# A change to a kernel

A Trainium2 kernel in Tile. Each change is traced through the code before it is run; then its result is given, and at the end why.

## The inputs

From the reference program:

~~~python
D_MODEL = 1024
BATCH = 1
SEQ = 1024
DEPTH = 2
CHUNK = 64
EPS = 1e-6
D_CONV = D_MODEL // 2
N_CONV_GROUPS = 4
CONV_WIDTH = 31
D_POOL = D_MODEL // 2
POOL_WINDOWS = (2, 4, 8, 16)
N_POOL_GROUPS = len(POOL_WINDOWS)
POOL_GROUP = D_POOL // N_POOL_GROUPS
HG_HEADS = 8
HG_DK = D_MODEL // HG_HEADS
HG_DV = HG_DK
D_HG = HG_HEADS * HG_DK
D_FF = -(-8 * D_MODEL // (3 * 256)) * 256
N_EVEN = (DEPTH + 1) // 2
N_ODD = DEPTH // 2
kernel_name = "hybrid_conformer_pool_hgrn2_trunk"
_drawn_inputs = setup_inputs
def setup_inputs(seed: int = 0) -> dict:
    key = jax.random.key(seed)
    ks = jax.random.split(key, 20)
    nrm = lambda k, shape, s: jax.random.normal(k, shape, jnp.float32) * s
    gain = lambda k, shape: 1.0 + 0.05 * jax.random.normal(k, shape, jnp.float32)
    d_in0 = 2 * D_CONV + D_POOL
    return {
        "x": jax.random.normal(ks[0], (BATCH, SEQ, D_MODEL), jnp.float32),
        "norm_mix_g": gain(ks[1], (DEPTH, D_MODEL)),
        "norm_ffn_g": gain(ks[2], (DEPTH, D_MODEL)),
        "final_g": gain(ks[3], (D_MODEL,)),
        "cp_w_in": nrm(ks[4], (N_EVEN, D_MODEL, d_in0), D_MODEL ** -0.5),
        "cp_dw_w": nrm(ks[5], (N_EVEN, CONV_WIDTH, D_CONV), CONV_WIDTH ** -0.5),
        "cp_dw_b": nrm(ks[6], (N_EVEN, D_CONV), 0.01),
        "cp_ln_g": gain(ks[7], (N_EVEN, D_CONV)),
        "cp_ln_b": nrm(ks[8], (N_EVEN, D_CONV), 0.01),
        "cp_pool_w": nrm(ks[9], (N_EVEN, N_POOL_GROUPS, POOL_GROUP, POOL_GROUP), POOL_GROUP ** -0.5),
        "cp_pool_scale": gain(ks[10], (N_EVEN, D_POOL)),
        "cp_w_out": nrm(ks[11], (N_EVEN, D_CONV + D_POOL, D_MODEL), (D_CONV + D_POOL) ** -0.5),
        "hg_w_in": nrm(ks[12], (N_ODD, D_MODEL, 4 * D_HG), D_MODEL ** -0.5),
        "hg_lb_logits": nrm(ks[13], (DEPTH, D_HG), 0.1),
        "hg_gn_g": gain(ks[14], (N_ODD, D_HG)),
        "hg_w_out": nrm(ks[15], (N_ODD, D_HG, D_MODEL), D_HG ** -0.5),
        "ffn_w1": nrm(ks[16], (DEPTH, D_MODEL, D_FF), D_MODEL ** -0.5),
        "ffn_w3": nrm(ks[17], (DEPTH, D_MODEL, D_FF), D_MODEL ** -0.5),
        "ffn_w2": nrm(ks[18], (DEPTH, D_FF, D_MODEL), D_FF ** -0.5),
    }
def setup_inputs(seed=0):
    import zlib
    import numpy as np
    out = dict(_drawn_inputs(seed))
    spreads = {}
    factors = {'cp_dw_b': 4.37, 'cp_ln_b': 8.0, 'hg_gn_g': 2.713}
    for name, (base, spread) in spreads.items():
        noise = np.random.default_rng([zlib.crc32(name.encode()), seed]).standard_normal(out[name].shape)
        drawn = base * np.exp(spread * noise) if base else spread * noise
        out[name] = __import__('jax').numpy.asarray(drawn.astype(out[name].dtype))
    for name, factor in factors.items():
        out[name] = (out[name] * factor).astype(out[name].dtype)
    return out
~~~

## The kernel

This version passes the check below. Parts that the changes do not touch are left out, as marked.

~~~python
from contextlib import ExitStack, nullcontext
import numpy as np
import concourse.bass as bass
import concourse.tile as tile
from concourse import mybir
from concourse._compat import with_exitstack
F32 = mybir.dt.float32
F32R = mybir.dt.float32r
I32 = mybir.dt.int32
U8 = mybir.dt.uint8
AF = mybir.ActivationFunctionType
ALU = mybir.AluOpType
AX = mybir.AxisListType
P = 128
T = 1024
D = 1024
KT = D // P
H = 512
NH = T // H
DCONV = 512
CW = 31
NC4 = DCONV // P
PAD = 32
DFF = 2816
NJ = DFF // P
HEADS = 8
EPS = 1e-6
PH = 4
PG = P // PH
PT = T // PH
PS = (CW - 2 + PH) // PH + 1
RSQRT_MAGIC = float(0x5F3759DF)
R_MIX, R_FFN, R_DWB, R_LNG, R_LNB, R_PSC, R_GN, R_LB, R_FIN, R_END = 0, 16, 32, 36, 40, 44, 48, 56, 72, 80
@with_exitstack
def trunk(ctx: ExitStack, tc: tile.TileContext, a, out):
    nc = tc.nc
    PSUM = bass.MemoryType.PSUM
    const = ctx.enter_context(tc.tile_pool(name="const", bufs=1))
    hpool = ctx.enter_context(tc.tile_pool(name="hpool", bufs=1))
    actp = ctx.enter_context(tc.tile_pool(name="actp", bufs=1))
    psg = ctx.enter_context(tc.tile_pool(name="psg", bufs=4, space=PSUM))
    psm = ctx.enter_context(tc.tile_pool(name="psm", bufs=4, space=PSUM))
    nacc = ctx.enter_context(tc.tile_pool(name="nacc", bufs=3))
    wpool = ctx.enter_context(tc.tile_pool(name="wpool", bufs=1))
    NACT, NRAW, NSPLIT = 48, 2, 3
    HI = 1_000_000
    def gbank(name):
        return psg.tile([P, H], F32, tag="g", name=name)
    def mbank(name):
        return psm.tile([P, H], F32, tag="m", name=name)
    def act(name):
        return actp.tile([P, H], F32R, tag="act", name=name, bufs=NACT)
    def f32(t):
        return t.bitcast(F32)
    ident = const.tile([P, P], F32, name="ident")
    prow = actp.tile([P, H], F32, tag="act", name="prow", bufs=NACT)[:R_END, :P]
    dwrow = actp.tile([P, H], F32, tag="act", name="dwrow", bufs=NACT)[:CW * NC4, :P]
    masks = const.tile([P, 9, 64], U8, name="masks")
    with tc.high_priority(offset=2 * HI):
        nc.scalar.dma_start(out=ident, in_=a["c_ident"])
        nc.scalar.dma_start(out=prow, in_=a["params"])
        nc.scalar.dma_start(out=dwrow, in_=a["cp_dw_w"][0].rearrange("j (c p) -> (j c) p", p=P))
    ones = const.tile([P, P], F32, name="ones")
    nc.vector.memset(ones, 1.0)
    ones_r = const.tile([P, P], F32R, name="ones_r")
    nc.vector.tensor_copy(ones_r, ones)
    prm = const.tile([P, R_END], F32, name="prm")
    dww = const.tile([P, CW, NC4], F32, name="dww")
    lb = const.tile([P, HEADS], F32, name="lb")
    oml = const.tile([P, HEADS], F32, name="oml")
    def setup_params():
        pt = mbank("pt_prm")
        nc.tensor.transpose(pt[:, :R_END], prow, ident[:R_END, :R_END])
        nc.vector.tensor_copy(prm, pt[:, :R_END])
    def setup_taps():
        pw = mbank("pt_dww")
        nc.tensor.transpose(pw[:, :CW * NC4], dwrow, ident[:CW * NC4, :CW * NC4])
        nc.vector.tensor_copy(dww.rearrange("p j c -> p (j c)"), pw[:, :CW * NC4])
    def setup_lower_bounds():
        l0, l1 = prm[:, R_LB:R_LB + 8], prm[:, R_LB + 8:R_LB + 16]
        e = const.tile([P, 2, HEADS], F32, name="lb_e")
        m = const.tile([P, HEADS], F32, name="lb_m")
        nc.vector.tensor_tensor(m, l0, l1, ALU.max)
        nc.vector.tensor_tensor(e[:, 0], l0, m, ALU.subtract)
        nc.vector.tensor_tensor(e[:, 1], l1, m, ALU.subtract)
        nc.scalar.activation(e, e, AF.Exp)
        nc.vector.tensor_tensor(m, e[:, 0], e[:, 1], ALU.add)
        nc.vector.reciprocal(m, m)
        nc.vector.tensor_tensor(e[:, 0], e[:, 0], m, ALU.mult)
        nc.vector.tensor_tensor(e[:, 1], e[:, 1], m, ALU.mult)
        nc.vector.tensor_tensor(m, e[:, 0], e[:, 1], ALU.add)
        nc.vector.tensor_tensor(lb, m, e[:, 0], ALU.subtract)
        nc.vector.tensor_scalar(oml, lb, -1.0, 1.0, ALU.mult, ALU.add)
    small = ctx.enter_context(tc.tile_pool(name="small", bufs=4))
    def rsqrt(v, n, name):
        y = small.tile([P, 8], F32, tag="rs_y", name=f"y_{name}")[:, :n]
        t = small.tile([P, 8], F32, tag="rs_t", name=f"t_{name}")[:, :n]
        nc.vector.tensor_scalar(y.bitcast(I32), v.bitcast(I32), -0.5, RSQRT_MAGIC, ALU.mult, ALU.add)
        for _ in range(3):
            nc.vector.scalar_tensor_tensor(t, y, -0.5, y, ALU.mult, ALU.mult)
            nc.vector.tensor_tensor(t, t, v, ALU.mult)
            nc.vector.scalar_tensor_tensor(y, t, 1.5, y, ALU.add, ALU.mult)
        return y
    def mean_rsqrt(ss, n, count, name):
        v = small.tile([P, 8], F32, tag="rs_v", name=f"v_{name}")[:, :n]
        nc.vector.tensor_scalar(v, ss, 1.0 / count, EPS, ALU.mult, ALU.add)
        return rsqrt(v, n, name)
    uid = [0]
    def load(src, shape, leng=None):
        uid[0] += 1
        i, n = uid[0], shape[0] * shape[1]
        raw = wpool.tile([P, 1024], F32, tag="wraw", name=f"wr{i}", bufs=NRAW)[:, :n]
        wh = wpool.tile([P, 1024], F32R, tag="wh", name=f"wh{i}", bufs=NSPLIT)[:, :n]
        wl = wpool.tile([P, 1024], F32R, tag="wl", name=f"wl{i}", bufs=NSPLIT)[:, :n]
        nc.sync.dma_start(out=raw.rearrange("p (a b) -> p a b", a=shape[0]), in_=src)
        nc.scalar.copy(wh, raw)
        (leng or nc.vector).tensor_tensor(wl, raw, f32(wh), ALU.subtract)
        v = lambda t: t.rearrange("p (a b) -> p a b", a=shape[0])
        return v(wh), v(wl)
    def cols(w, m0, nm=1, k0=0, nk=None):
        nk = nk or w.shape[0] // P
        return w[k0 * P:(k0 + nk) * P, m0 * P:(m0 + nm) * P].rearrange("(a p) b -> p a b", p=P), (nk, nm * P)
    last_product = []
    def gemm_steps(ps, w, mo, xs, start=True, stop=True, ks=None):
        wh, wl = w
        ks = list(ks if ks is not None else range(len(xs)))
        for i, k in enumerate(ks):
            xh, xl = xs[k]
            lh, ll = wh[:, k, mo * P:(mo + 1) * P], wl[:, k, mo * P:(mo + 1) * P]
            with tc.issue_after(last_product[0]) if i == 0 and last_product else nullcontext():
                nc.tensor.matmul(ps, lh, xh, start=start and i == 0, stop=False)
            nc.tensor.matmul(ps, lh, xl, start=False, stop=False)
            mm = nc.tensor.matmul(ps, ll, xh, start=False, stop=stop and i == len(ks) - 1)
            yield
        last_product[:] = [mm.ins]
    def gemm(*args, **kw):
        for _ in gemm_steps(*args, **kw):
            pass
    def split(src, name, scale=None, leng=None):
        hi, lo = act(f"{name}h"), act(f"{name}l")
        if scale is None:
            nc.scalar.copy(hi, src)
            (leng or nc.vector).tensor_tensor(lo, src, f32(hi), ALU.subtract)
        else:
            nc.scalar.activation(hi, src, AF.Copy, scale=scale)
            nc.vector.scalar_tensor_tensor(lo, src, scale, f32(hi), ALU.mult, ALU.subtract)
        return hi, lo
    hT = [[hpool.tile([P, H], F32, tag=f"h{k}_{hf}", name=f"h{k}_{hf}") for hf in range(NH)] for k in range(KT)]
    def staged(name):
        return actp.tile([P, H], F32, tag="act", name=name, bufs=NACT)
    def temp(name):
        return nacc.tile([P, H], F32, tag="tmp", name=name)
    def broadcast(y, name, bank=mbank):
        yh = small.tile([P, 4], F32R, tag="bc_h", name=f"yh_{name}")
        yl = small.tile([P, 4], F32, tag="bc_l", name=f"yl_{name}")
        nc.vector.tensor_copy(yh, y)
        nc.vector.tensor_tensor(yl, y, f32(yh), ALU.subtract)
        bc = bank(f"bc_{name}")
        for i, v in enumerate((f32(yh), yl)):
            dg = temp(f"dg{i}_{name}").bitcast(F32R)
            nc.vector.tensor_tensor(dg.rearrange("p (t q) -> p t q", q=P), ident.unsqueeze(1).to_broadcast([P, 4, P]),
                                    v.unsqueeze(2).to_broadcast([P, 4, P]), ALU.mult)
            nc.tensor.matmul(bc, ones_r, dg, start=i == 0, stop=i == 1)
        return bc
    class Norm:
        def __init__(self, name, grow, last=False):
            self.name, self.grow, self.last = name, grow, last
            self.acc, self.n = [None] * NH, [0] * NH
            self.xs = [[None] * KT for _ in range(NH)]
        def gather(self, k, hf):
            g = prm[:, self.grow + k:self.grow + k + 1]
            if self.n[hf] == 0:
                self.acc[hf] = nacc.tile([P, H], F32, tag="nacc", name=f"nacc_{self.name}{hf}", bufs=2)
                nc.scalar.activation(self.acc[hf], hT[k][hf], AF.Square)
            else:
                sq = temp(f"sq_{self.name}{k}_{hf}")
                nc.scalar.activation(sq, hT[k][hf], AF.Square)
                (nc.vector if self.last else nc.gpsimd).tensor_tensor(self.acc[hf], self.acc[hf], sq, ALU.add)
            self.n[hf] += 1
            if self.last:
                nc.scalar.activation(hT[k][hf], hT[k][hf], AF.Copy, scale=g)
            else:
                self.xs[hf][k] = split(hT[k][hf], f"hn_{self.name}{k}_{hf}", scale=g)
        def rstd(self, hf):
            ps = mbank(f"ss_{self.name}{hf}")
            for t in range(4):
                nc.tensor.matmul(ps[:, t:t + 1], self.acc[hf][:, t * P:(t + 1) * P], ones[:, 0:1], start=True, stop=True)
            return mean_rsqrt(ps[:, :4], 4, D, f"{self.name}{hf}")
        def rows(self, hf, y):
            ps = broadcast(y, f"{self.name}{hf}")
            bc = nacc.tile([P, H], F32, tag="nacc", name=f"bcs_{self.name}{hf}", bufs=2)
            nc.scalar.copy(bc, ps)
            return bc
    def add_residual(k, hf, ps):
        nc.vector.tensor_tensor(hT[k][hf], hT[k][hf], ps, ALU.add)
    def layer0_mixer(norm_next):
        with tc.tile_pool(name="m0", bufs=2, reuse_waits="tile") as pool:
            xs = [[None] * KT for _ in range(NH)]
            rs, ys = [None] * NH, [None] * NH
            def load_x(hf):
                xt = []
                for t in range(4):
                    xt.append([staged(f"x{hf}_{t}_{i}") for i in range(2)])
                    for i in range(2):
                        nc.sync.dma_start(out=xt[t][i], in_=a["x"][0, hf * H + t * P:hf * H + (t + 1) * P, i * H:(i + 1) * H])
                return xt
            def squares(hf, xt):
                v = small.tile([P, 8], F32, tag="x_ss", name=f"x_ss{hf}", bufs=2)
                for t in range(4):
                    for i in range(2):
                        nc.scalar.activation(temp(f"xq{hf}_{t}_{i}"), xt[t][i], AF.Square,
                                             accum_out=v[:, 4 * i + t:4 * i + t + 1])
                return v
            def row_norms(hf, v):
                nc.vector.tensor_tensor(v[:, :4], v[:, :4], v[:, 4:], ALU.add)
                ys[hf] = mean_rsqrt(v[:, :4], 4, D, f"x{hf}")
                ps = broadcast(ys[hf], f"x{hf}")
                rs[hf] = nacc.tile([P, H], F32, tag="nacc", name=f"bcs_x{hf}", bufs=2)
                nc.scalar.copy(rs[hf], ps)
            def transpose_in(hf, xt, k, bank=mbank):
                ps = bank(f"xT{hf}_{k}")
                for t in range(4):
                    o = k % 4 * P
                    nc.tensor.transpose(ps[:, t * P:(t + 1) * P], xt[t][k // 4][:, o:o + P], ident)
                return ps
            def keep(hf, k, ps):
                xs[hf][k] = split(ps, f"hn0_{k}_{hf}", scale=prm[:, R_MIX + k:R_MIX + k + 1])
            def hold(hf, k, ps):
                if k % 2:
                    nc.vector.tensor_copy(hT[k][hf], ps)
                else:
                    nc.scalar.copy(hT[k][hf], ps)
            ats = [None] * NC4
            def glu_tile(c):
                if c < NC4 - 1:
                    at = pool.tile([P, PAD + T], F32, tag="a", name=f"a{c}", bufs=2)
                    nc.gpsimd.memset(at[:, :PAD], 0.0)
                else:
                    at = [staged(f"a{c}_{i}") for i in range(2)]
                ats[c] = at
                return at
            def glu(at, c, wv, wg, halves=range(NH)):
                pvs = []
                for hf in halves:
# ... lines 245 to 247 left out
                for hf, pv in zip(halves, pvs):
# ... lines 249 to 252 left out
                    nc.scalar.activation(sg, sg, AF.Sigmoid)
                    if c < NC4 - 1:
                        o = at[:, PAD + hf * H:PAD + (hf + 1) * H]
                        nc.vector.tensor_tensor(o, pv, rs[hf], ALU.mult)
                        nc.vector.tensor_tensor(o, o, sg, ALU.mult)
                        continue
                    v = temp(f"av{c}_{hf}s")
                    nc.vector.tensor_tensor(v, pv, rs[hf], ALU.mult)
                    v, sg = (x.rearrange("p (t r) -> p t r", r=PH) for x in (v, sg))
                    for i in range(2):
                        o = at[i].rearrange("p (r t) -> p t r", r=2)[:, hf * PT // 2:(hf + 1) * PT // 2, :]
                        nc.vector.tensor_tensor(o, v[:, :, 2 * i:2 * i + 2], sg[:, :, 2 * i:2 * i + 2], ALU.mult)
            w_in = a["cp_w_in"][0]
            w_out = a["cp_w_out"][0]
            with tc.high_priority(offset=2 * HI):
                x0 = load_x(0)
                setup_params()
                setup_taps()
                wv = load(*cols(w_in, 0), leng=nc.gpsimd)
                at = glu_tile(0)
                v0 = squares(0, x0)
                pend = [(0, k, transpose_in(0, x0, k, gbank if 3 < k < 7 else mbank)) for k in range(KT)]
                for p in pend:
                    keep(*p)
                wg = load(*cols(w_in, 4), leng=nc.gpsimd)
                x1 = load_x(1)
                for p in pend:
                    hold(*p)
                for k in range(KT):
                    ps = transpose_in(1, x1, k)
                    keep(1, k, ps)
# ... lines 284 to 293 left out
            band = pool.tile([P, 2, NC4, P], F32, name="band", bufs=1)
            nc.sync.dma_start(out=band, in_=a["c_band"].rearrange("p (b g t) -> p b g t", b=2, t=P))
            bprev = pool.tile([P, NC4, 16], F32, name="bprev", bufs=1)
            nc.sync.dma_start(out=bprev, in_=a["c_bprev"].rearrange("p (g t) -> p g t", t=16))
            yc = [pool.tile([P, T], F32, tag=f"y{c}", name=f"y{c}", bufs=1) for c in range(NC4)]
            ybuf = [[y[:, hf * H:(hf + 1) * H] for hf in range(NH)] for y in yc]
            def tap(at, j, t0, n):
                o = PAD - CW + 1 + j + t0
                return at[:, o:o + n]
            def conv(c, t0, n):
                acc, at = yc[c][:, t0:t0 + n], ats[c]
                for j in range(CW):
                    if j == 0:
                        nc.vector.tensor_scalar(acc, tap(at, j, t0, n), dww[:, j, c:c + 1],
                                                prm[:, R_DWB + c:R_DWB + c + 1], ALU.mult, ALU.add)
                    else:
                        nc.vector.scalar_tensor_tensor(acc, tap(at, j, t0, n), dww[:, j, c:c + 1], acc,
                                                       ALU.mult, ALU.add)
            traw = pool.tile([P, PH * PS * PH], F32, name="traw", bufs=1)
            nc.sync.dma_start(out=traw, in_=a["conv_taps"])
            taps = [pool.tile([P, PH * PS * PH], F32, name=f"taps{z}", bufs=1) for z in "hl"]
            nc.scalar.copy(taps[0].bitcast(F32R), traw)
            nc.vector.tensor_tensor(taps[1], traw, taps[0], ALU.subtract)
            diag = pool.tile([P, PG], F32, name="diag", bufs=1)
# ... lines 318 to 334 left out
            def conv_blocks(i, n):
                uid[0] += 1
                w = []
                for t, z in zip(taps, "hl"):
                    m = wpool.tile([P, 1024], F32R, tag=f"w{z}", name=f"cw{z}{i}", bufs=NSPLIT)[:, :n * P]
                    nc.gpsimd.tensor_tensor(
                        m.rearrange("p (a b) -> p a b", b=PG), diag.unsqueeze(1).to_broadcast([P, n * PH, PG]),
                        t[:, i * PH:(i + n) * PH].unsqueeze(2).to_broadcast([P, n * PH, PG]), ALU.mult)
                    w.append(m.rearrange("p (a b) -> p a b", b=P))
                return w
# ... lines 345 to 372 left out
            def project_a(c):
                with tc.high_priority(offset=HI):
                    wv, wg = load(*cols(w_in, c)), load(*cols(w_in, 4 + c))
                    glu(glu_tile(c), c, wv, wg)
# ... lines 377 to 381 left out
            with tc.high_priority(offset=HI):
# ... lines 383 to 385 left out
                def project_u(g, hf):
                    if hf == 0:
                        wu = load(*cols(w_in, 8 + g))
                        wp = pool.tile([P, P], F32, tag="wp", name=f"wp{g}", bufs=2)
                        nc.sync.dma_start(out=wp, in_=a["cp_pool_w"][0, g])
                        us["w"] = wu, wp
                    wu, wp = us["w"]
                    pu = gbank(f"u{g}_{hf}")
                    gemm(pu, wu, 0, xs[hf])
                    u = temp(f"u{g}_{hf}")
                    nc.scalar.copy(u, pu)
                    us[g, hf] = u, wp
                def map_u(g, hf):
                    u, wp = us[g, hf]
                    ps = mbank(f"uw{g}_{hf}")
                    for t in range(4):
                        nc.tensor.matmul(ps[:, t * P:(t + 1) * P], u[:, t * P:(t + 1) * P], wp, start=True, stop=True)
                    v = staged(f"v{g}_{hf}")
                    for t in range(4):
                        nc.scalar.activation(v[:, t * P:(t + 1) * P], ps[:, t * P:(t + 1) * P], AF.Copy,
                                             scale=ys[hf][:, t:t + 1])
                    vs[g, hf] = v
                def mean_u(g, hf):
                    v = vs[g, hf]
                    ps = mbank(f"um{g}_{hf}")
                    for t in range(4):
                        first = hf == 0 and t == 0
                        o = ps[:, t * P:(t + 1) * P]
                        nc.tensor.matmul(o, v[:, t * P:(t + 1) * P], band[:, 0 if first else 1, g], start=True, stop=first)
                        if not first:
                            pv = v[:, (t - 1) * P:t * P] if t else vs[g, 0][:, 3 * P:]
                            nc.tensor.matmul(o[:, :16], pv, bprev[:, g], start=False, stop=True)
                    ps_[hf][g] = split(ps, f"p{g}_{hf}", scale=prm[:, R_PSC + g:R_PSC + g + 1])
# ... lines 419 to 439 left out
            for hf in range(NH):
# ... lines 441 to 444 left out
                with tc.high_priority(offset=HI + HI // 2):
# ... lines 446 to 460 left out
                    bc = broadcast(y, f"ln{hf}")
                    for c in range(NC4):
                        t = temp(f"ly{hf}_{c}")
                        nc.vector.tensor_tensor(t, ybuf[c][hf], bc, ALU.mult)
                        nc.scalar.activation(t, t, AF.Silu, scale=prm[:, R_LNG + c:R_LNG + c + 1],
                                             bias=prm[:, R_LNB + c:R_LNB + c + 1])
                        as_[hf][c] = split(t, f"a{c}_{hf}")
            for hf in range(NH):
                for m2 in range(4):
                    wo = load(*cols(w_out, 2 * m2, 2, 0, 4))
                    for mo in range(2):
                        po = gbank(f"oa{m2}_{mo}_{hf}")
                        gemm(po, wo, mo, as_[hf])
                        add_residual(2 * m2 + mo, hf, po)
                        norm_next.gather(2 * m2 + mo, hf)
            setup_lower_bounds()
    BLOCKS = [2, 4, 4, 4, 4, 4]
    def ffn(layer, norm, norm_next, done=None):
        w1, w3, w2 = a["ffn_w1"][layer], a["ffn_w3"][layer], a["ffn_w2"][layer]
        nm = f"f{layer}"
        xs = norm.xs
        rs = [None] * NH
        j0 = 0
        for b, nb in enumerate(BLOCKS):
            hid = [[None] * nb for _ in range(NH)]
            for j in range(j0, j0 + nb):
                u1, u3 = load(*cols(w1, j)), load(*cols(w3, j))
                for hf in range(NH):
                    p1, p3 = gbank(f"{nm}p1_{j}_{hf}"), gbank(f"{nm}p3_{j}_{hf}")
                    gemm(p1, u1, 0, xs[hf])
                    if j == 0:
                        y = norm.rstd(hf)
                    gemm(p3, u3, 0, xs[hf])
                    if j == 0:
                        rs[hf] = norm.rows(hf, y)
                    s, u = temp(f"{nm}s{j}_{hf}"), temp(f"{nm}u{j}_{hf}")
                    nc.vector.tensor_tensor(s, p1, rs[hf], ALU.mult)
                    nc.scalar.activation(s, s, AF.Silu)
                    nc.vector.tensor_tensor(u, p3, rs[hf], ALU.mult)
                    nc.vector.tensor_tensor(s, s, u, ALU.mult)
                    hid[hf][j - j0] = split(s, f"{nm}g{j}_{hf}")
            last = b == len(BLOCKS) - 1
            per = 8 // nb
            def down(mg, hf, w):
                for mo in range(per):
                    po = gbank(f"{nm}o{b}_{mg}_{mo}_{hf}")
                    gemm(po, w, mo, hid[hf])
                    add_residual(mg + mo, hf, po)
                    if last:
                        norm_next.gather(mg + mo, hf)
            for halves in ([0], [1]) if last else (range(NH),):
                for mg in range(0, KT, per):
                    w = load(*cols(w2, mg, per, j0, nb))
                    for hf in halves:
                        down(mg, hf, w)
                if last and done is not None:
                    done(halves[0])
            j0 += nb
    def hgrn(pool, norm, norm_next):
        w_in, w_out = a["hg_w_in"][0], a["hg_w_out"][0]
        xs = norm.xs
        rs, ys = [None] * NH, [None] * NH
        state = [None] * HEADS
        def tl(tag, name, bufs):
            return pool.tile([P, H], F32, tag=tag, name=name, bufs=bufs)
        BEFORE = {0: 7, 2: 4, 4: 5, 6: 3, "k": 2, "S": 2, "o": 1, "T": 8}
        OUT_AT = {3: ([0, 1],), 7: ([2, 3], [4, 5])}
        def project(hd, tiles):
            F, Q, K, G, V = tiles
            pf = [None] * NH
            def forget(hf):
                if hd == 0:
                    rs[hf] = norm.rows(hf, ys[hf])
                f = tl("F", f"F{hd}_{hf}", 2)
                nc.vector.tensor_tensor(f, pf[hf], rs[hf], ALU.mult)
                nc.scalar.activation(f, f, AF.Sigmoid)
                nc.vector.tensor_scalar(f, f, oml[:, hd:hd + 1], lb[:, hd:hd + 1], ALU.mult, ALU.add)
                k = tl("K", f"K{hd}_{hf}", 2)
                nc.vector.tensor_scalar(k, f, -1.0, 1.0, ALU.mult, ALU.add)
                F[hf], K[hf] = f, k
            w = load(*cols(w_in, 8 + hd))
            for hf in range(NH):
                pf[hf] = gbank(f"pf{hd}_{hf}")
                yield from gemm_steps(pf[hf], w, 0, xs[hf])
                if hd == 0:
                    ys[hf] = norm.rstd(hf)
                    if hf:
                        forget(0)
                else:
                    forget(hf)
            w = load(*cols(w_in, hd))
            for hf in range(NH):
                ps = gbank(f"pq{hd}_{hf}")
                yield from gemm_steps(ps, w, 0, xs[hf])
                if hd == 0 and hf == 0:
                    forget(1)
                Q[hf] = tl("Q", f"Q{hd}_{hf}", 2)
                nc.vector.tensor_tensor(Q[hf], ps, rs[hf], ALU.mult)
            w = load(*cols(w_in, 16 + hd))
            for hf in range(NH):
                ps = gbank(f"pi{hd}_{hf}")
                yield from gemm_steps(ps, w, 0, xs[hf])
                vt = temp(f"VT{hd}_{hf}")
                nc.scalar.copy(vt, ps)
                pv = mbank(f"pV{hd}_{hf}")
                for c in range(4):
                    nc.tensor.transpose(pv[:, c * P:(c + 1) * P], vt[:, c * P:(c + 1) * P], ident)
                V[hf] = tl("V", f"V{hd}_{hf}", 3)
                for c in range(4):
                    nc.scalar.activation(V[hf][:, c * P:(c + 1) * P], pv[:, c * P:(c + 1) * P], AF.Copy,
                                         scale=ys[hf][:, c:c + 1])
            w = load(*cols(w_in, 24 + hd))
            for hf in range(NH):
                ps = gbank(f"pg{hd}_{hf}")
                yield from gemm_steps(ps, w, 0, xs[hf])
                G[hf] = tl("G", f"G{hd}_{hf}", 2)
                nc.vector.tensor_tensor(G[hf], ps, rs[hf], ALU.mult)
                sg = temp(f"sg{hd}_{hf}")
                nc.scalar.activation(sg, G[hf], AF.Sigmoid)
                nc.vector.tensor_tensor(G[hf], G[hf], sg, ALU.mult)
        def recur(hd, hf, late, F, Q, K, G, V):
            nm = f"{hd}_{hf}"
            ch = [slice(c * P, (c + 1) * P) for c in range(4)]
            pd = mbank(f"pd{nm}")
            for c in range(4):
                nc.tensor.matmul(pd[:, ch[c]], K[:, ch[c]], Q[:, ch[c]], start=True, stop=True)
            S = tl("S", f"S{nm}", 1)
            nc.vector.tensor_tensor(S.rearrange("p (c q) -> p c q", q=P), pd.rearrange("p (c q) -> p c q", q=P),
                                    ident.unsqueeze(1).to_broadcast([P, 4, P]), ALU.mult)
            nc.vector.tensor_tensor(Q, Q, F, ALU.mult)
            tot = F
            for lv in range(0, 6, 2):
# ... lines 593 to 596 left out
                M = pool.tile([P, 3, H // 2], F32, tag="M", name=f"M{nm}_{lv}", bufs=1)
                m1 = M[:, 1].rearrange("p (b two n) -> p b two n", two=2, n=n)
                def mult(o, x, i):
                    nc.vector.tensor_tensor(o, x, t4[:, :, i:i + 1].to_broadcast([P, nb, x.shape[2]]), ALU.mult)
# ... lines 601 to 617 left out
                u2 = small.tile([P, 2 * nb], F32, tag=f"tot{lv}", name=f"tot{nm}_{lv}", bufs=1)
                nc.vector.tensor_tensor(u2, t2[:, :, 0], t2[:, :, 1], ALU.mult)
                u2 = u2.rearrange("p (b two) -> p b two", two=2)
                nt = small.tile([P, nb], F32, tag=f"tot{lv + 1}", name=f"tot{nm}_{lv + 1}", bufs=1)
# ... lines 622 to 638 left out
            for c in range(4):
                nc.tensor.matmul(pl[:64, c * 64:(c + 1) * 64], kv[:, c, 0, :], qv[:, c, 1, :], start=True, stop=True)
            nc.scalar.copy(sv[:64, :, 1, :], pl[:64, :256].rearrange("p (c n) -> p c n", n=64))
            nc.vector.tensor_tensor(qv[:, :, 1, :], qv[:, :, 1, :], tv[:, :, 0:1].to_broadcast([P, 4, 64]), ALU.mult)
            nc.vector.tensor_tensor(kv[:, :, 0, :], kv[:, :, 0, :], tv[:, :, 1:2].to_broadcast([P, 4, 64]), ALU.mult)
            nt = small.tile([P, 4], F32, tag="tot6", name=f"tot{nm}_6", bufs=2)
            nc.vector.tensor_tensor(nt, tv[:, :, 0], tv[:, :, 1], ALU.mult)
            tot = nt
            yield BEFORE["k"]
            pk = mbank(f"pk{nm}")
            for c in range(4):
                nc.tensor.transpose(pk[:, ch[c]], K[:, ch[c]], ident)
            kt = temp(f"KT{nm}")
            nc.scalar.copy(kt, pk)
            yield BEFORE["S"]
            pS = mbank(f"pS{nm}")
            nst = 4 if hf == 0 else 3
            for c in range(nst):
                nc.tensor.matmul(pS[:, ch[c]], kt[:, ch[c]], V[:, ch[c]], start=True, stop=True)
            st = tl("st", f"st{nm}", 2)
            before = [state[hd]]
            for c in range(nst):
                if before[-1] is None:
                    nc.vector.tensor_copy(st[:, ch[c]], pS[:, ch[c]])
                else:
                    nc.vector.scalar_tensor_tensor(st[:, ch[c]], before[-1], tot[:, c:c + 1], pS[:, ch[c]],
                                                   ALU.mult, ALU.add)
                before.append(st[:, ch[c]])
            state[hd] = before[-1]
            yield BEFORE["o"]
            po = mbank(f"po{nm}")
            for c in range(4):
                s0 = before[c]
                nc.tensor.matmul(po[:, ch[c]], S[:, ch[c]], V[:, ch[c]], start=True, stop=s0 is None)
                if s0 is not None:
                    nc.tensor.matmul(po[:, ch[c]], Q[:, ch[c]], s0, start=False, stop=True)
            sq = temp(f"osq{nm}")
            nc.scalar.activation(sq, po, AF.Square)
            ss = small.tile([P, 4], F32, tag="oss", name=f"oss{nm}", bufs=2)
            nc.vector.tensor_reduce(ss, sq.rearrange("p (c q) -> p c q", q=P), AX.X, ALU.add)
            y = mean_rsqrt(ss, 4, P, f"o{nm}")
            on = temp(f"on{nm}")
            nc.vector.tensor_tensor(on.rearrange("p (c q) -> p c q", q=P), po.rearrange("p (c q) -> p c q", q=P),
                                    y.unsqueeze(2).to_broadcast([P, 4, P]), ALU.mult)
            def gate():
                pT = mbank(f"poT{nm}")
                for c in range(4):
                    nc.tensor.transpose(pT[:, ch[c]], on[:, ch[c]], ident)
                og = temp(f"og{nm}")
                nc.vector.scalar_tensor_tensor(og, pT, prm[:, R_GN + hd:R_GN + hd + 1], G, ALU.mult, ALU.mult)
                ogs[hf][hd] = split(og, f"og{nm}")
            late.append(gate)
        ogs = [[None] * HEADS for _ in range(NH)]
        def project_out(hds, halves, final=False):
            n = len(hds)
            per = 8 // n
            for mg in range(0, KT, per):
                w = load(*cols(w_out, mg, per, hds[0], n))
                for mo in range(per):
                    for hf in halves:
                        po = gbank(f"ho{hds[0]}_{mg}_{mo}_{hf}")
                        yield from gemm_steps(po, w, mo, [ogs[hf][h] for h in hds])
                        add_residual(mg + mo, hf, po)
                        if final:
                            norm_next.gather(mg + mo, hf)
        def new_tiles():
            return [[None] * NH for _ in range(5)]
        def filler(hd, tiles):
            if hd + 1 < HEADS:
                yield from project(hd + 1, tiles)
            for hds in OUT_AT.get(hd, ()):
                yield from project_out(hds, range(NH))
        pr = new_tiles()
        for _ in project(0, pr):
            pass
        for hd in range(HEADS):
            nxt = new_tiles()
            fill = filler(hd, nxt)
            late, due = [], []
            def advance(n):
                for _ in range(n):
                    next(fill, None)
                    for d in list(due):
                        d[0] -= 1
                        if d[0] <= 0:
                            due.remove(d)
                            d[1]()
            for hf in range(NH):
                for n in recur(hd, hf, late, *(x[hf] for x in pr)):
                    advance(n)
                due += [[BEFORE["T"], g] for g in late]
                late.clear()
            while due:
                advance(1)
            for _ in fill:
                pass
            pr = nxt
        for hf in range(NH):
            for _ in project_out([6, 7], [hf], True):
                pass
    def finish(pool, norm, hf):
        y = norm.rstd(hf)
        for t in range(4):
            ob = pool.tile([P, D], F32, tag="ob", name=f"ob{hf}_{t}", bufs=5)
            for g in range(2):
                ps = mbank(f"fo{hf}_{t}_{g}")
                for i in range(4):
                    nc.tensor.transpose(ps[:, i * P:(i + 1) * P], hT[4 * g + i][hf][:, t * P:(t + 1) * P], ident)
                o = ob[:, g * H:(g + 1) * H]
                if g:
                    nc.scalar.activation(o, ps, AF.Copy, scale=y[:, t:t + 1])
                else:
                    nc.vector.tensor_scalar(o, ps, y[:, t:t + 1], None, ALU.mult)
            nc.sync.dma_start(out=out[0, hf * H + t * P:hf * H + (t + 1) * P, :], in_=ob)
    n_f0, n_m1, n_f1 = Norm("nf0", R_FFN), Norm("nm1", R_MIX + 8), Norm("nf1", R_FFN + 8)
    n_out = Norm("no", R_FIN, last=True)
    layer0_mixer(n_f0)
    ffn(0, n_f0, n_m1)
    with tc.tile_pool(name="m1", bufs=3, reuse_waits="tile") as pool:
        hgrn(pool, n_m1, n_f1)
    with tc.tile_pool(name="f1", bufs=3, reuse_waits="tile") as pool:
        ffn(1, n_f1, n_out, lambda hf: finish(pool, n_out, hf))
def _level_masks():
    s, i = np.arange(P)[:, None], np.arange(64)
    m = np.zeros((P, 9, 64), np.float32)
    for lv in range(3):
        n = 4 ** lv
        t = (i // n) * 2 * n + n + i % n
        m[:, 3 * lv] = (s // (2 * n) == t // (2 * n)) & (s % (2 * n) < n)
        t = (i // (2 * n)) * 4 * n + 2 * n + i % (2 * n)
        same = s // (4 * n) == t // (4 * n)
        m[:, 3 * lv + 1] = same & (s % (4 * n) // n == 1)
        m[:, 3 * lv + 2] = same & (s % (4 * n) // n == 0)
    return m.reshape(P, 9 * 64)
def _bands():
    s, t = np.arange(P)[:, None], np.arange(P)[None, :]
    own, prev = np.zeros((P, 2, NC4, P)), np.zeros((P, NC4, 16))
    for g in range(NC4):
        w = 2 << g
        inside = (s <= t) & (s > t - w)
        own[:, 0, g] = inside / np.minimum(t + 1, w) - (s == t)
        own[:, 1, g] = inside / w - (s == t)
        prev[:, g] = (s - P > t - w)[:, :16] / w
    return own.reshape(P, -1).astype(np.float32), prev.reshape(P, -1).astype(np.float32)
def _conv_taps(w):
    m = np.zeros((PH, PG, PH, PS, PH), w.dtype)
    for r in range(PH):
        for k in range(PS):
            for o in range(PH):
                lag = PH * k + o - r
                if 0 <= lag < CW:
                    m[r, :, :, k, o] = w[CW - 1 - lag].reshape(PH, PG).T
    return m.reshape(P, PH * PS * PH)
_INS = ["x", "cp_w_in", "cp_dw_w", "cp_pool_w", "cp_w_out", "hg_w_in", "hg_w_out", "ffn_w1", "ffn_w3", "ffn_w2"]
_PARAMS = ["norm_mix_g", "norm_ffn_g", "cp_dw_b", "cp_ln_g", "cp_ln_b", "cp_pool_scale", "hg_gn_g", "hg_lb_logits",
           "final_g"]
def kernel(**inputs):
# ... lines 796 to 805 left out
    for n, v in arrays.items():
        feed[f"in_{n}"] = v
        aps[n] = nc.dram_tensor(f"in_{n}", v.shape, mybir.dt.from_np(v.dtype), kind="ExternalInput").ap()
    out = nc.dram_tensor("out_0", (1, T, D), F32, kind="ExternalOutput").ap()
# ... lines 810 to 814 left out
~~~

## The check

Each version is built for the chip and then run in the instruction-level simulator with its race detector on. The run must end, and the outputs must be finite and agree with the reference within bounds. A version can fail by a data race, a semaphore race, a deadlock, NaN or inf, wrong values, a read of memory that it has not written, or a refusal by the build. The simulator fills memory that was never written with NaN and refuses most reads of bytes that still belong to an earlier tile. Tile gives a tile its slot at its first write; tiles of one tag take their slots in the order in which the code first writes them, while other ready work may be reordered; a deadlock over slots is found when the kernel is built.

## Change 1, to the kernel above

~~~diff
--- before.py
+++ after.py
@@ -60,19 +60,17 @@
         nc.scalar.dma_start(out=ident, in_=a["c_ident"])
         nc.scalar.dma_start(out=prow, in_=a["params"])
         nc.scalar.dma_start(out=dwrow, in_=a["cp_dw_w"][0].rearrange("j (c p) -> (j c) p", p=P))
-    ones = const.tile([P, P], F32, name="ones")
-    nc.vector.memset(ones, 1.0)
-    ones_r = const.tile([P, P], F32R, name="ones_r")
-    nc.vector.tensor_copy(ones_r, ones)
+    ones_r = const.tile([P, P], F32R, name="ones")
+    ones = f32(ones_r)
+    nc.scalar.activation(ones_r, ident, AF.Identity, scale=0.0, bias=1.0)
     prm = const.tile([P, R_END], F32, name="prm")
-    dww = const.tile([P, CW, NC4], F32, name="dww")
     lb = const.tile([P, HEADS], F32, name="lb")
     oml = const.tile([P, HEADS], F32, name="oml")
     def setup_params():
         pt = mbank("pt_prm")
         nc.tensor.transpose(pt[:, :R_END], prow, ident[:R_END, :R_END])
         nc.vector.tensor_copy(prm, pt[:, :R_END])
-    def setup_taps():
+    def setup_taps(dww):
         pw = mbank("pt_dww")
         nc.tensor.transpose(pw[:, :CW * NC4], dwrow, ident[:CW * NC4, :CW * NC4])
         nc.vector.tensor_copy(dww.rearrange("p j c -> p (j c)"), pw[:, :CW * NC4])
@@ -165,34 +163,40 @@
     class Norm:
         def __init__(self, name, grow, last=False):
             self.name, self.grow, self.last = name, grow, last
-            self.acc, self.n = [None] * NH, [0] * NH
+            self.acc = [None] * NH
             self.xs = [[None] * KT for _ in range(NH)]
-        def gather(self, k, hf):
+        def gather(self, k, hf, t0=0, n=H):
             g = prm[:, self.grow + k:self.grow + k + 1]
-            if self.n[hf] == 0:
-                self.acc[hf] = nacc.tile([P, H], F32, tag="nacc", name=f"nacc_{self.name}{hf}", bufs=2)
-                nc.scalar.activation(self.acc[hf], hT[k][hf], AF.Square)
+            t = slice(t0, t0 + n)
+            h = hT[k][hf][:, t]
+            if k == 0:
+                if t0 == 0:
+                    self.acc[hf] = nacc.tile([P, H], F32, tag="nacc", name=f"nacc_{self.name}{hf}", bufs=2)
+                nc.scalar.activation(self.acc[hf][:, t], h, AF.Square)
             else:
-                sq = temp(f"sq_{self.name}{k}_{hf}")
-                nc.scalar.activation(sq, hT[k][hf], AF.Square)
-                (nc.vector if self.last else nc.gpsimd).tensor_tensor(self.acc[hf], self.acc[hf], sq, ALU.add)
-            self.n[hf] += 1
+                sq = temp(f"sq_{self.name}{k}_{hf}_{t0}")[:, :n]
+                nc.scalar.activation(sq, h, AF.Square)
+                acc = self.acc[hf][:, t]
+                (nc.vector if self.last else nc.gpsimd).tensor_tensor(acc, acc, sq, ALU.add)
             if self.last:
-                nc.scalar.activation(hT[k][hf], hT[k][hf], AF.Copy, scale=g)
+                nc.scalar.activation(h, h, AF.Copy, scale=g)
             else:
-                self.xs[hf][k] = split(hT[k][hf], f"hn_{self.name}{k}_{hf}", scale=g)
-        def rstd(self, hf):
-            ps = mbank(f"ss_{self.name}{hf}")
-            for t in range(4):
-                nc.tensor.matmul(ps[:, t:t + 1], self.acc[hf][:, t * P:(t + 1) * P], ones[:, 0:1], start=True, stop=True)
-            return mean_rsqrt(ps[:, :4], 4, D, f"{self.name}{hf}")
+                self.xs[hf][k] = split(h, f"hn_{self.name}{k}_{hf}", scale=g)
+        def rstd(self, hf, t0=0, n=H):
+            nt = n // P
+            ps = mbank(f"ss_{self.name}{hf}_{t0}")
+            for t in range(nt):
+                o = t0 + t * P
+                nc.tensor.matmul(ps[:, t:t + 1], self.acc[hf][:, o:o + P], ones[:, 0:1], start=True, stop=True)
+            return mean_rsqrt(ps[:, :nt], nt, D, f"{self.name}{hf}_{t0}")
         def rows(self, hf, y):
             ps = broadcast(y, f"{self.name}{hf}")
             bc = nacc.tile([P, H], F32, tag="nacc", name=f"bcs_{self.name}{hf}", bufs=2)
             nc.scalar.copy(bc, ps)
             return bc
-    def add_residual(k, hf, ps):
-        nc.vector.tensor_tensor(hT[k][hf], hT[k][hf], ps, ALU.add)
+    def add_residual(k, hf, ps, t0=0, n=H):
+        h = hT[k][hf][:, t0:t0 + n]
+        nc.vector.tensor_tensor(h, h, ps, ALU.add)
     def layer0_mixer(norm_next):
         with tc.tile_pool(name="m0", bufs=2, reuse_waits="tile") as pool:
             xs = [[None] * KT for _ in range(NH)]
@@ -267,7 +271,8 @@
             with tc.high_priority(offset=2 * HI):
                 x0 = load_x(0)
                 setup_params()
-                setup_taps()
+                dww = pool.tile([P, CW, NC4], F32, name="dww", bufs=1)
+                setup_taps(dww)
                 wv = load(*cols(w_in, 0), leng=nc.gpsimd)
                 at = glu_tile(0)
                 v0 = squares(0, x0)
@@ -475,12 +480,15 @@
                         norm_next.gather(2 * m2 + mo, hf)
             setup_lower_bounds()
     BLOCKS = [2, 4, 4, 4, 4, 4]
+    LAST_STEPS = (2, 4, 6)
+    LAST_SPANS = [[(0, 0, H)], [(1, 0, H // 2)], [(1, H // 2, H // 2)]]
     def ffn(layer, norm, norm_next, done=None):
         w1, w3, w2 = a["ffn_w1"][layer], a["ffn_w3"][layer], a["ffn_w2"][layer]
         nm = f"f{layer}"
         xs = norm.xs
         rs = [None] * NH
         j0 = 0
+        pending = iter(())
         for b, nb in enumerate(BLOCKS):
             hid = [[None] * nb for _ in range(NH)]
             for j in range(j0, j0 + nb):
@@ -501,20 +509,32 @@
                     hid[hf][j - j0] = split(s, f"{nm}g{j}_{hf}")
             last = b == len(BLOCKS) - 1
             per = 8 // nb
-            def down(mg, hf, w):
+            def down(mg, hf, w, t0=0, n=H):
                 for mo in range(per):
-                    po = gbank(f"{nm}o{b}_{mg}_{mo}_{hf}")
-                    gemm(po, w, mo, hid[hf])
-                    add_residual(mg + mo, hf, po)
+                    po = gbank(f"{nm}o{b}_{mg}_{mo}_{hf}_{t0}")[:, :n]
+                    gemm(po, w, mo, [tuple(x[:, t0:t0 + n] for x in xhl) for xhl in hid[hf]])
+                    add_residual(mg + mo, hf, po, t0, n)
+                    if mg + mo in LAST_STEPS:
+                        next(pending, None)
                     if last:
-                        norm_next.gather(mg + mo, hf)
-            for halves in ([0], [1]) if last else (range(NH),):
+                        norm_next.gather(mg + mo, hf, t0, n)
+            if not last:
+                spans = [[(0, 0, H), (1, 0, H)]]
+            elif done is None:
+                spans = [[(0, 0, H)], [(1, 0, H)]]
+            else:
+                spans = LAST_SPANS
+            for span in spans:
                 for mg in range(0, KT, per):
                     w = load(*cols(w2, mg, per, j0, nb))
-                    for hf in halves:
-                        down(mg, hf, w)
+                    for sp in span:
+                        down(mg, sp[0], w, *sp[1:])
                 if last and done is not None:
-                    done(halves[0])
+                    for _ in pending:
+                        pass
+                    pending = done(*span[0])
+            for _ in pending:
+                pass
             j0 += nb
     def hgrn(pool, norm, norm_next):
         w_in, w_out = a["hg_w_in"][0], a["hg_w_out"][0]
@@ -525,8 +545,33 @@
             return pool.tile([P, H], F32, tag=tag, name=name, bufs=bufs)
         BEFORE = {0: 7, 2: 4, 4: 5, 6: 3, "k": 2, "S": 2, "o": 1, "T": 8}
         OUT_AT = {3: ([0, 1],), 7: ([2, 3], [4, 5])}
+        V = [[None] * NH for _ in range(HEADS)]
+        def values(pair, hf):
+            hds = range(2 * pair, 2 * pair + 2)
+            for hd in hds:
+                V[hd][hf] = tl("V", f"V{hd}_{hf}", 4)
+            ps = [gbank(f"pv{pair}_{hf}_{i}") for i in range(2)]
+            for k in range(KT):
+                if k % 4 == 0:
+                    w = load(*cols(w_in, 16 + 2 * pair, 2, k, 4))
+                wh, wl = (x[:, k % 4, :] for x in w)
+                for t in range(4):
+                    o = ps[t // 2][:, t % 2 * 2 * P:(t % 2 + 1) * 2 * P]
+                    xh, xl = (x[:, t * P:(t + 1) * P] for x in xs[hf][k])
+                    with tc.issue_after(last_product[0]) if k == 0 else nullcontext():
+                        mm = nc.tensor.matmul(o, xh, wh, start=k == 0 and t % 2 == 0, stop=False)
+                    nc.tensor.matmul(o, xh, wl, start=False, stop=False)
+                    nc.tensor.matmul(o, xl, wh, start=False, stop=k == KT - 1 and t % 2 == 1)
+                    last_product[:] = [mm.ins]
+                    if t % 2:
+                        yield
+            for t in range(4):
+                for i, hd in enumerate(hds):
+                    o = (t % 2 * 2 + i) * P
+                    nc.scalar.activation(V[hd][hf][:, t * P:(t + 1) * P], ps[t // 2][:, o:o + P], AF.Copy,
+                                         scale=ys[hf][:, t:t + 1])
         def project(hd, tiles):
-            F, Q, K, G, V = tiles
+            F, Q, K, G = tiles
             pf = [None] * NH
             def forget(hf):
                 if hd == 0:
@@ -556,19 +601,7 @@
                     forget(1)
                 Q[hf] = tl("Q", f"Q{hd}_{hf}", 2)
                 nc.vector.tensor_tensor(Q[hf], ps, rs[hf], ALU.mult)
-            w = load(*cols(w_in, 16 + hd))
-            for hf in range(NH):
-                ps = gbank(f"pi{hd}_{hf}")
-                yield from gemm_steps(ps, w, 0, xs[hf])
-                vt = temp(f"VT{hd}_{hf}")
-                nc.scalar.copy(vt, ps)
-                pv = mbank(f"pV{hd}_{hf}")
-                for c in range(4):
-                    nc.tensor.transpose(pv[:, c * P:(c + 1) * P], vt[:, c * P:(c + 1) * P], ident)
-                V[hf] = tl("V", f"V{hd}_{hf}", 3)
-                for c in range(4):
-                    nc.scalar.activation(V[hf][:, c * P:(c + 1) * P], pv[:, c * P:(c + 1) * P], AF.Copy,
-                                         scale=ys[hf][:, c:c + 1])
+            yield from values(hd // 2, hd % 2)
             w = load(*cols(w_in, 24 + hd))
             for hf in range(NH):
                 ps = gbank(f"pg{hd}_{hf}")
@@ -578,7 +611,7 @@
                 sg = temp(f"sg{hd}_{hf}")
                 nc.scalar.activation(sg, G[hf], AF.Sigmoid)
                 nc.vector.tensor_tensor(G[hf], G[hf], sg, ALU.mult)
-        def recur(hd, hf, late, F, Q, K, G, V):
+        def recur(hd, hf, late, F, Q, K, G):
             nm = f"{hd}_{hf}"
             ch = [slice(c * P, (c + 1) * P) for c in range(4)]
             pd = mbank(f"pd{nm}")
@@ -654,7 +687,7 @@
             pS = mbank(f"pS{nm}")
             nst = 4 if hf == 0 else 3
             for c in range(nst):
-                nc.tensor.matmul(pS[:, ch[c]], kt[:, ch[c]], V[:, ch[c]], start=True, stop=True)
+                nc.tensor.matmul(pS[:, ch[c]], kt[:, ch[c]], V[hd][hf][:, ch[c]], start=True, stop=True)
             st = tl("st", f"st{nm}", 2)
             before = [state[hd]]
             for c in range(nst):
@@ -669,7 +702,7 @@
             po = mbank(f"po{nm}")
             for c in range(4):
                 s0 = before[c]
-                nc.tensor.matmul(po[:, ch[c]], S[:, ch[c]], V[:, ch[c]], start=True, stop=s0 is None)
+                nc.tensor.matmul(po[:, ch[c]], S[:, ch[c]], V[hd][hf][:, ch[c]], start=True, stop=s0 is None)
                 if s0 is not None:
                     nc.tensor.matmul(po[:, ch[c]], Q[:, ch[c]], s0, start=False, stop=True)
             sq = temp(f"osq{nm}")
@@ -702,7 +735,7 @@
                         if final:
                             norm_next.gather(mg + mo, hf)
         def new_tiles():
-            return [[None] * NH for _ in range(5)]
+            return [[None] * NH for _ in range(4)]
         def filler(hd, tiles):
             if hd + 1 < HEADS:
                 yield from project(hd + 1, tiles)
@@ -736,19 +769,22 @@
         for hf in range(NH):
             for _ in project_out([6, 7], [hf], True):
                 pass
-    def finish(pool, norm, hf):
-        y = norm.rstd(hf)
-        for t in range(4):
+    def finish(pool, norm, hf, t0, n):
+        y = norm.rstd(hf, t0, n)
+        for i in range(n // P):
+            if i % 2 == 0:
+                yield
+            t = t0 // P + i
             ob = pool.tile([P, D], F32, tag="ob", name=f"ob{hf}_{t}", bufs=5)
             for g in range(2):
                 ps = mbank(f"fo{hf}_{t}_{g}")
-                for i in range(4):
-                    nc.tensor.transpose(ps[:, i * P:(i + 1) * P], hT[4 * g + i][hf][:, t * P:(t + 1) * P], ident)
+                for k in range(4):
+                    nc.tensor.transpose(ps[:, k * P:(k + 1) * P], hT[4 * g + k][hf][:, t * P:(t + 1) * P], ident)
                 o = ob[:, g * H:(g + 1) * H]
                 if g:
-                    nc.scalar.activation(o, ps, AF.Copy, scale=y[:, t:t + 1])
+                    nc.scalar.activation(o, ps, AF.Copy, scale=y[:, i:i + 1])
                 else:
-                    nc.vector.tensor_scalar(o, ps, y[:, t:t + 1], None, ALU.mult)
+                    nc.vector.tensor_scalar(o, ps, y[:, i:i + 1], None, ALU.mult)
             nc.sync.dma_start(out=out[0, hf * H + t * P:hf * H + (t + 1) * P, :], in_=ob)
     n_f0, n_m1, n_f1 = Norm("nf0", R_FFN), Norm("nm1", R_MIX + 8), Norm("nf1", R_FFN + 8)
     n_out = Norm("no", R_FIN, last=True)
@@ -757,7 +793,7 @@
     with tc.tile_pool(name="m1", bufs=3, reuse_waits="tile") as pool:
         hgrn(pool, n_m1, n_f1)
     with tc.tile_pool(name="f1", bufs=3, reuse_waits="tile") as pool:
-        ffn(1, n_f1, n_out, lambda hf: finish(pool, n_out, hf))
+        ffn(1, n_f1, n_out, lambda *span: finish(pool, n_out, *span))
 def _level_masks():
     s, i = np.arange(P)[:, None], np.arange(64)
     m = np.zeros((P, 9, 64), np.float32)
~~~

### Trace

1. Diff in order.
 - `ones_r` becomes a const F32R tile written by one ScalarE activation over `ident`; `ones` is its F32 view.
 - `dww` moves from const to pool m0, and `setup_taps(dww)` receives it.
 - `Norm.gather` takes a column span, and tests `k == 0` instead of a counter. `rstd` takes a span. `add_residual` takes a span.
 - `ffn` gains `pending`, `LAST_STEPS` and `LAST_SPANS`; `down` works on spans with PSUM banks sliced to `n`.
 - `values(pair, hf)` is new. It fills V for two heads with x as the stationary operand, using two "g" banks, tag "V" with bufs 3 to 4, and weights of shape 4 x 256.
 - `project` drops the per-head V block for `yield from values(hd // 2, hd % 2)`. `recur` reads `V[hd][hf]`. `new_tiles` returns 4 lists.
 - `finish` becomes a generator over a span.

2. `nc.scalar.activation(ones_r, ident, AF.Identity, scale=0.0, bias=1.0)`. Does anything poison the ones? `ident` is loaded whole by DMA before the read and is finite, so 0*x+1 = 1.0 in every element, exact in any rounding. The F32 view shares the same bytes, written by this one instruction. Both operands are SBUF, [128,128]. Closed.

3. `dww`: who writes it before `conv` reads it? `setup_taps(dww)` copies 124 columns from PSUM, and 31*4 = 124. The name is bound in `layer0_mixer` before `conv` is called, so the closure finds it. Closed by `nc.vector.tensor_copy(dww.rearrange(...), ...)`.

4. `gather` with `if k == 0`: is k = 0 always first for each half? The mixer runs `2 * m2 + mo` from 0; `down` runs `mg + mo` from 0; `project_out` runs mg from 0. For spans (1,0,256) and (1,256,256), the tile is made only at `t0 == 0`, and each span's k = 0 writes its own columns. Every accumulator column is written before it is added to. Closed.

5. Last FFN block, layer 1. nb = 4, per = 2, so k runs 0 to 7 per span.
 - Span 0 covers half 0; `pending` is empty, then becomes `finish(0,0,512)`, not started.
 - Span 1: at k = 2 `rstd(0,0,512)` runs, then yields; at k = 4 rows t = 0,1; at k = 6 rows t = 2,3. Then `finish(1,0,256)` replaces it.
 - Span 2: k = 2 gives rstd with nt = 2, k = 4 gives t = 0,1. The last generator, `finish(1,256,256)`, is drained by the trailing `for _ in pending`, with t = 2,3 and y columns 0,1.
 
 All eight output rows of 128 are stored. `pending` is a closure variable of `ffn`, so `down` sees each rebinding. Layer 0 keeps `iter(())`. Closed.

6. `values`, PSUM bits. Only k = 0 with even t uses start, once per bank. For t = 0, columns 0:256 start and clear the bank's bits; t = 1 at 256:512 finds them clear and overwrites, then adds. The Trainium skill's PSUM page allows first_mm on only the first matmul in a bank when groups use disjoint columns. Columns: head i at token block t is `(t % 2 * 2 + i) * P`, which matches the 256-wide weight pair. Weights: `cols(w_in, 16 + 2*pair, 2, k, 4)` at k = 0 and 4 gives 4*256 = 1024 columns, which fits the `wh` tile. Closed.

7. Is `V[hd][hf]` written before each read? Who writes which:
 - `project(0)` runs `values(0, 0)`, writing V[0][0] and V[1][0].
 - `project(1)` runs `values(0, 1)`, writing V[0][1] and V[1][1].
 
 `project(0)` is drained up front. `project(1)` is the filler of head 0, advanced while `recur(0, 0)` and `recur(0, 1)` are emitted. So the read of V[0][1] in `recur(0, 1)` depends on how far that filler has come.

8. Yields in `project(1)`, counting `next` calls. pf: 2 halves x 8 steps = 16. pq: 16 more, 32 in all. `values`: 8 k x 2 (odd t) = 16, 48 in all. The four-by-two activations that write V stand after the last yield, so they are emitted by call 49. The `tl("V", ...)` calls run at call 33, so from there the name is a tile but nothing has been written.

9. Advances emitted by `recur`, from `BEFORE = {0: 7, 2: 4, 4: 5, 6: 3, "k": 2, "S": 2, "o": 1, "T": 8}`. The yields for 0, 2, 4 and 6 lie in left-out lines; the printed keys give one each for lv = 0, 2, 4 and one for 6. Then one `recur` advances 7+4+5+3+2+2+1 = 24.
 - `recur(0,0)`: calls 1 to 24. It reads V[0][0], which is written.
 - `recur(0,1)` up to and including `yield BEFORE["S"]`: 7+4+5+3+2+2 = 23, calls 25 to 47.
 
 Then `nc.tensor.matmul(pS[:, ch[c]], kt[:, ch[c]], V[hd][hf][:, ch[c]], ...)` reads V[0][1] after call 47. Its writer comes at call 49.

10. Could something advance the filler further? `due` only counts down inside `advance`, and the gate makes no `next(fill)`. `while due` runs after both `recur` calls. The next read, `po`, comes after call 48, still one short. Nothing printed drains `fill` between halves. In the removed block V came from `project(0)` for both halves of head 0, so this dependence is new.

11. What does the early read meet? In code order the matmul reads a tile with no earlier write, so there is no read-after-write edge to hold it; the later activation would only be a write after that read. The bytes are unwritten or an older tile's. Every even head repeats this, because heads 2, 4 and 6 also get half 1 from their filler.

12. V slots, briefly: order V00, V10, V01, V11, then V20 takes V00's slot after `recur(0,0)` has finished reading. Four slots suffice by lifetime; `values` holds two of the four "g" banks. No other fault stands out.

13. The forecast rests on step 9: the first even head reads its half-1 values two filler steps before they are written. That order is fixed by emission, so it holds on every schedule. The remaining doubt is the unseen yield lines of `recur`, where two more advances would close it. A read of unwritten memory is the expected first failure.

Verdict before the run: it reads memory that it has not written, or goes out of bounds (chance of passing: 13 in 100).

### Result

The version read memory that it had not written, or went out of bounds.

~~~text
RuntimeError: Attempt to read data for sbuf tensor V0_1_7680 (id: 904) accessed memory that's potentially conflicting with
  - y0_533 (line 303, id: 126)
~~~

## Trying a fix

Steps 8 to 11 found this fault. The message's `V0_1` is the half-1 value tile of head 0, read before `values(0, 1)` wrote it; `y0` (id 126, line 303) is an older tile on those bytes. The repair must write V earlier in the filler.

~~~diff
--- before.py
+++ after.py
@@ -594,4 +594,5 @@
                 else:
                     forget(hf)
+            yield from values(hd // 2, hd % 2)
             w = load(*cols(w_in, hd))
             for hf in range(NH):
@@ -602,5 +603,4 @@
                 Q[hf] = tl("Q", f"Q{hd}_{hf}", 2)
                 nc.vector.tensor_tensor(Q[hf], ps, rs[hf], ALU.mult)
-            yield from values(hd // 2, hd % 2)
             w = load(*cols(w_in, 24 + hd))
             for hf in range(NH):
~~~

V is now written at call 33, after 16 steps of pf and 16 of `values`, ahead of the read that likely follows call 47. In `project(0)`, `ys[0]` is already set. The four "g" banks hold pf0, pf1 and two value banks; `forget(0)` frees one for pq. Q is written later, which eases its slots. V20 and V30 find V00 and V01 released. A numeric fault hidden so far is the main remaining risk. Chance of passing: 86 in 100.

The patched version passed the check.

The pass bears the reorder out; by the code V is written at call 33 (not run on a chip). An earlier place in the filler is not the only repair, as "must" would have it: more advances before the pS matmul would also emit the write first. It cures the fault for heads 2, 4 and 6 too, since all share the one moved line. All of the change is kept. In `project(0)`, of these four tiles only pf1 still has a read to come in the code when pq starts, because `forget(0)` has read pf0 and the activations at the end of `values` have read both value banks. The read after call 47 assumes yields in left-out lines, as "likely" says.

## Why change 1 failed

The deciding rule is in the check's text: most reads of bytes that still belong to an earlier tile are refused, and this matmul's read of `V[0][1]` is one of them. Before the change, `project(hd)` wrote both halves of V for its own head and was drained by `for _ in fill` or the first loop before `recur` read them. By the code, a chip would be harmed: the matmul precedes its producer on every run and would use stale bytes (not run).

The trace in hindsight. Steps 8 to 10 decided it. The count of step 8 holds: 16 + 16 + 16 = 48 yields put the writes in call 49. On the yields that step 9 assumes, 47 calls precede the pS matmul and 48 the po read.

Step 9, and step 13 after it, assumed one yield for each of the keys 0, 2, 4 and 6 in left-out lines. The message bears that out only as far as the read coming before the write. It also settles step 11's "unwritten or an older tile's" for the latter.

Step 11's repeat in heads 2, 4 and 6 follows from the same counts, but no run reached those heads unrepaired. The patched version's pass shows no second fault behind the first.

To carry over. When a producer moves into a generator that is advanced in steps beside its consumer, count the `next` calls emitted before the first read against the call in which the write is emitted. A tile object that already exists under the name is no sign that it has been written.
